# RMS norms streamed chunk by chunk: squares, norm sums, normalised output and first projection tile overlapped with the phases on either side

A Trainium2 kernel in raw Bass, reviewed for correctness before it was run.

## The reference

~~~python
import math
import jax, jax.numpy as jnp
from jax import lax
import numpy as np
D_MODEL = 1024
BATCH = 1
SEQ = 256
DEPTH = 2
DEC_BATCH = 8
DEC_SEQ = 1
PAST_LEN = 2048
PAGE_SIZE = 128
N_META = 16
D_A = D_MODEL // 2
S5_GROUP = 16
S5_GROUPS = D_A // S5_GROUP
S5_STATE = 64
DT_MIN = 1e-3
DT_MAX = 1e-1
D_B = D_MODEL // 2
RW_HEAD = 64
RW_HEADS = D_B // RW_HEAD
LORA_W = 64
LORA_A = 64
LORA_G = 128
GN_EPS = 64e-5
P_RW = 3 * D_B + LORA_W + LORA_A + LORA_G
P_IN = D_A + P_RW + 2 * D_MODEL
D_FF = 2816
N_EXPERTS = 8
TOP_K = 2
D_EXPERT = 3584
N_DENSE = (DEPTH + 1) // 2
N_MOE = DEPTH // 2
RMS_EPS = 1e-6
kernel_name = 'hybrid_gated_s5_rwkv7_moe_step'
def rmsnorm(x, g):
    xf = x.astype(jnp.float32)
    y = xf * lax.rsqrt(jnp.mean(xf * xf, axis=-1, keepdims=True) + RMS_EPS)
    return (y * g.astype(jnp.float32)).astype(x.dtype)
def swiglu(h, w1, w3, w2):
    return (jax.nn.silu(h @ w1) * (h @ w3)) @ w2
def moe_ffn(h, w_router, w1, w3, w2):
    logits = (h @ w_router).astype(jnp.float32)
    top_v, top_i = lax.top_k(logits, TOP_K)
    gates = jax.nn.softmax(top_v, axis=-1)
    combine = jnp.sum(jax.nn.one_hot(top_i, N_EXPERTS, dtype=jnp.float32) * gates[..., None], axis=-2)
    combine = combine.astype(h.dtype)
    out = jnp.zeros_like(h)
    for e in range(N_EXPERTS):
        out = out + combine[..., e:e + 1] * swiglu(h, w1[e], w3[e], w2[e])
    return out
def _cplx_affine_combine(e1, e2):
    a1r, a1i, b1r, b1i = e1
    a2r, a2i, b2r, b2i = e2
    return (a1r * a2r - a1i * a2i,
            a1r * a2i + a1i * a2r,
            a2r * b1r - a2i * b1i + b2r,
            a2r * b1i + a2i * b1r + b2i)
def s5_branch(u, x0_re, x0_im, lam_re, lam_im, log_dt, b_re, b_im, c_re, c_im, d_skip, w_glu1, w_glu2):
    f32 = jnp.float32
    bsz, t_len, _ = u.shape
    uf = u.astype(f32).reshape(bsz, t_len, S5_GROUPS, S5_GROUP)
    lr = lam_re.astype(f32)
    li = lam_im.astype(f32)
    dt = jnp.exp(log_dt.astype(f32))[:, None]
    mag = jnp.exp(lr * dt)
    ab_re = mag * jnp.cos(li * dt)
    ab_im = mag * jnp.sin(li * dt)
    den = lr * lr + li * li
    q_re = ((ab_re - 1.0) * lr + ab_im * li) / den
    q_im = (ab_im * lr - (ab_re - 1.0) * li) / den
    bu_re = jnp.einsum('btgc,gpc->btgp', uf, b_re.astype(f32))
    bu_im = jnp.einsum('btgc,gpc->btgp', uf, b_im.astype(f32))
    bb_re = q_re * bu_re - q_im * bu_im
    bb_im = q_re * bu_im + q_im * bu_re
    x0r = x0_re.astype(f32)
    x0i = x0_im.astype(f32)
    bb_re = bb_re.at[:, 0].add(ab_re * x0r - ab_im * x0i)
    bb_im = bb_im.at[:, 0].add(ab_re * x0i + ab_im * x0r)
    a_re = jnp.broadcast_to(ab_re, (1, t_len) + ab_re.shape)
    a_im = jnp.broadcast_to(ab_im, (1, t_len) + ab_im.shape)
    _, _, xs_re, xs_im = lax.associative_scan(_cplx_affine_combine, (a_re, a_im, bb_re, bb_im), axis=1)
    y = (jnp.einsum('btgp,gcp->btgc', xs_re, c_re.astype(f32))
         - jnp.einsum('btgp,gcp->btgc', xs_im, c_im.astype(f32))
         + d_skip.astype(f32).reshape(S5_GROUPS, S5_GROUP) * uf)
    y = jax.nn.gelu(y.reshape(bsz, t_len, D_A)).astype(u.dtype)
    out = (y @ w_glu1) * jax.nn.sigmoid(y @ w_glu2)
    return out, xs_re[:, -1], xs_im[:, -1]
def rwkv7_branch(p, shift0, s0, mu, w0, w_up, a0, a_up, g_up, k_k, k_a, r_k, gn_g, gn_b, w_bo):
    f32 = jnp.float32
    bsz, t_len, _ = p.shape
    prev = jnp.concatenate([shift0[:, None].astype(p.dtype), p[:, :-1]], axis=1)
    z = (p + (prev - p) * mu).astype(f32)
    o1, o2, o3 = D_B, 2 * D_B, 3 * D_B
    o4 = o3 + LORA_W
    o5 = o4 + LORA_A
    r = z[..., :o1]
    k = z[..., o1:o2]
    v = z[..., o2:o3]
    zw = z[..., o3:o4]
    za = z[..., o4:o5]
    zg = z[..., o5:]
    w_log = -jax.nn.softplus(-(w0 + jnp.tanh(zw) @ w_up)) - 0.5
    decay = jnp.exp(-jnp.exp(w_log))
    a = jax.nn.sigmoid(a0 + za @ a_up)
    g = jax.nn.sigmoid(zg) @ g_up
    def heads(t):
        return t.reshape(bsz, t_len, RW_HEADS, RW_HEAD)
    kk = heads(k * k_k)
    kk = kk / jnp.maximum(jnp.linalg.norm(kk, axis=-1, keepdims=True), 1e-12)
    k = k * (1.0 + (a - 1.0) * k_a)
    rh, kh, vh, wh, ah = heads(r), heads(k), heads(v), heads(decay), heads(a)
    def tm(t):
        return jnp.swapaxes(t, 0, 1)
    def step(s, inp):
        r_t, w_t, k_t, v_t, kk_t, a_t = inp
        sa = jnp.einsum('bhvk,bhk->bhv', s, -kk_t)
        s = (s * w_t[:, :, None, :]
             + sa[..., None] * (kk_t * a_t)[:, :, None, :]
             + v_t[..., None] * k_t[:, :, None, :])
        return s, jnp.einsum('bhvk,bhk->bhv', s, r_t)
    s_fin, o = lax.scan(step, s0.astype(f32), (tm(rh), tm(wh), tm(kh), tm(vh), tm(kk), tm(ah)))
    o = tm(o)
    mean = jnp.mean(o, axis=-1, keepdims=True)
    var = jnp.mean(jnp.square(o - mean), axis=-1, keepdims=True)
    o = ((o - mean) * lax.rsqrt(var + GN_EPS)).reshape(bsz, t_len, D_B) * gn_g + gn_b
    bonus = (jnp.sum(rh * kh * r_k, axis=-1, keepdims=True) * vh).reshape(bsz, t_len, D_B)
    out = ((o + bonus) * g).astype(p.dtype) @ w_bo
    return out, s_fin, p[:, -1].astype(f32)
def trunk(x, s5_re0, s5_im0, rw_s0, rw_sh0, W):
    new_re, new_im, new_s, new_sh = [], [], [], []
    o_a = D_A
    o_b = D_A + P_RW
    o_c = o_b + D_MODEL
    for l in range(DEPTH):
        h = rmsnorm(x, W['norm_mix'][l])
        proj = h @ W['w_in'][l]
        ya, xr, xi = s5_branch(proj[..., :o_a], s5_re0[l], s5_im0[l],
                               W['s5_lam_re'][l], W['s5_lam_im'][l], W['s5_log_dt'][l],
                               W['s5_b_re'][l], W['s5_b_im'][l], W['s5_c_re'][l], W['s5_c_im'][l],
                               W['s5_d'][l], W['s5_glu1'][l], W['s5_glu2'][l])
        yb, s_fin, sh = rwkv7_branch(proj[..., o_a:o_b], rw_sh0[l], rw_s0[l],
                                     W['rw_mu'][l], W['rw_w0'][l], W['rw_w_up'][l], W['rw_a0'][l],
                                     W['rw_a_up'][l], W['rw_g_up'][l], W['rw_k_k'][l], W['rw_k_a'][l],
                                     W['rw_r_k'][l], W['rw_gn_g'][l], W['rw_gn_b'][l], W['rw_w_bo'][l])
        m = (jax.nn.sigmoid(proj[..., o_b:o_c]) * ya.astype(x.dtype)
             + jax.nn.sigmoid(proj[..., o_c:]) * yb.astype(x.dtype))
        x = x + m @ W['w_out'][l]
        h2 = rmsnorm(x, W['norm_ffn'][l])
        j = l // 2
        if l % 2 == 0:
            x = x + swiglu(h2, W['ffn_w1'][j], W['ffn_w3'][j], W['ffn_w2'][j])
        else:
            x = x + moe_ffn(h2, W['moe_router'][j], W['moe_w1'][j], W['moe_w3'][j], W['moe_w2'][j])
        new_re.append(xr)
        new_im.append(xi)
        new_s.append(s_fin)
        new_sh.append(sh)
    y = rmsnorm(x, W['norm_final'])
    return (y, jnp.stack(new_re), jnp.stack(new_im), jnp.stack(new_s), jnp.stack(new_sh))
def setup_inputs(seed: int = 0) -> dict:
    key = jax.random.key(seed)
    ks = list(jax.random.split(key, 48))
    it = iter(ks)
    f32 = jnp.float32
    def nrm(shape, scale):
        return scale * jax.random.normal(next(it), shape, f32)
    def unif(shape, lo, hi):
        return jax.random.uniform(next(it), shape, f32, lo, hi)
    G, P, C, H, N = S5_GROUPS, S5_STATE, S5_GROUP, RW_HEADS, RW_HEAD
    lam_im_base = jnp.broadcast_to(math.pi * jnp.arange(P, dtype=f32), (DEPTH, G, P))
    return {
        'x_prompt': nrm((BATCH, SEQ, D_MODEL), 1.0),
        'x_sample': nrm((DEC_BATCH, DEC_SEQ, D_MODEL), 1.0),
        'state_s5_re': nrm((DEPTH, DEC_BATCH, G, P), 0.5),
        'state_s5_im': nrm((DEPTH, DEC_BATCH, G, P), 0.5),
        'state_rwkv': nrm((DEPTH, DEC_BATCH, H, N, N), 0.2),
        'state_shift': nrm((DEPTH, DEC_BATCH, P_RW), 1.0),
        'meta_tokens': nrm((N_META, D_MODEL), 1.0),
        'norm_mix': 1.0 + nrm((DEPTH, D_MODEL), 0.05),
        'w_in': nrm((DEPTH, D_MODEL, P_IN), D_MODEL ** -0.5),
        's5_lam_re': -0.5 + nrm((DEPTH, G, P), 0.01),
        's5_lam_im': lam_im_base + nrm((DEPTH, G, P), 0.01),
        's5_log_dt': unif((DEPTH, G), math.log(DT_MIN), math.log(DT_MAX)),
        's5_b_re': nrm((DEPTH, G, P, C), (2 * C) ** -0.5),
        's5_b_im': nrm((DEPTH, G, P, C), (2 * C) ** -0.5),
        's5_c_re': nrm((DEPTH, G, C, P), (2 * P) ** -0.5),
        's5_c_im': nrm((DEPTH, G, C, P), (2 * P) ** -0.5),
        's5_d': nrm((DEPTH, D_A), 1.0),
        's5_glu1': nrm((DEPTH, D_A, D_MODEL), D_A ** -0.5),
        's5_glu2': nrm((DEPTH, D_A, D_MODEL), D_A ** -0.5),
        'rw_mu': unif((DEPTH, P_RW), 0.0, 1.0),
        'rw_w0': -2.0 + nrm((DEPTH, D_B), 0.5),
        'rw_w_up': nrm((DEPTH, LORA_W, D_B), 0.1),
        'rw_a0': nrm((DEPTH, D_B), 0.1),
        'rw_a_up': nrm((DEPTH, LORA_A, D_B), 0.5 * LORA_A ** -0.5),
        'rw_g_up': nrm((DEPTH, LORA_G, D_B), LORA_G ** -0.5),
        'rw_k_k': 0.85 + nrm((DEPTH, D_B), 0.05),
        'rw_k_a': 1.0 + nrm((DEPTH, D_B), 0.05),
        'rw_r_k': nrm((DEPTH, H, N), 0.1),
        'rw_gn_g': 1.0 + nrm((DEPTH, D_B), 0.05),
        'rw_gn_b': nrm((DEPTH, D_B), 0.02),
        'rw_w_bo': nrm((DEPTH, D_B, D_MODEL), D_B ** -0.5),
        'w_out': nrm((DEPTH, D_MODEL, D_MODEL), D_MODEL ** -0.5),
        'norm_ffn': 1.0 + nrm((DEPTH, D_MODEL), 0.05),
        'ffn_w1': nrm((N_DENSE, D_MODEL, D_FF), D_MODEL ** -0.5),
        'ffn_w3': nrm((N_DENSE, D_MODEL, D_FF), D_MODEL ** -0.5),
        'ffn_w2': nrm((N_DENSE, D_FF, D_MODEL), D_FF ** -0.5),
        'moe_router': nrm((N_MOE, D_MODEL, N_EXPERTS), D_MODEL ** -0.5),
        'moe_w1': nrm((N_MOE, N_EXPERTS, D_MODEL, D_EXPERT), D_MODEL ** -0.5),
        'moe_w3': nrm((N_MOE, N_EXPERTS, D_MODEL, D_EXPERT), D_MODEL ** -0.5),
        'moe_w2': nrm((N_MOE, N_EXPERTS, D_EXPERT, D_MODEL), D_EXPERT ** -0.5),
        'norm_final': 1.0 + nrm((D_MODEL,), 0.05),
    }
def reference(x_prompt, x_sample, state_s5_re, state_s5_im, state_rwkv, state_shift,
              meta_tokens, norm_mix, w_in, s5_lam_re, s5_lam_im, s5_log_dt, s5_b_re, s5_b_im,
              s5_c_re, s5_c_im, s5_d, s5_glu1, s5_glu2, rw_mu, rw_w0, rw_w_up, rw_a0, rw_a_up,
              rw_g_up, rw_k_k, rw_k_a, rw_r_k, rw_gn_g, rw_gn_b, rw_w_bo, w_out, norm_ffn,
              ffn_w1, ffn_w3, ffn_w2, moe_router, moe_w1, moe_w3, moe_w2, norm_final):
    W = dict(norm_mix=norm_mix, w_in=w_in, s5_lam_re=s5_lam_re, s5_lam_im=s5_lam_im,
             s5_log_dt=s5_log_dt, s5_b_re=s5_b_re, s5_b_im=s5_b_im, s5_c_re=s5_c_re,
             s5_c_im=s5_c_im, s5_d=s5_d, s5_glu1=s5_glu1, s5_glu2=s5_glu2, rw_mu=rw_mu,
             rw_w0=rw_w0, rw_w_up=rw_w_up, rw_a0=rw_a0, rw_a_up=rw_a_up, rw_g_up=rw_g_up,
             rw_k_k=rw_k_k, rw_k_a=rw_k_a, rw_r_k=rw_r_k, rw_gn_g=rw_gn_g, rw_gn_b=rw_gn_b,
             rw_w_bo=rw_w_bo, w_out=w_out, norm_ffn=norm_ffn, ffn_w1=ffn_w1, ffn_w3=ffn_w3,
             ffn_w2=ffn_w2, moe_router=moe_router, moe_w1=moe_w1, moe_w3=moe_w3,
             moe_w2=moe_w2, norm_final=norm_final)
    f32 = jnp.float32
    bsz = x_prompt.shape[0]
    meta = jnp.broadcast_to(meta_tokens.astype(x_prompt.dtype)[None], (bsz, N_META, D_MODEL))
    xp = jnp.concatenate([meta, x_prompt], axis=1)
    z_re = jnp.zeros((DEPTH, bsz, S5_GROUPS, S5_STATE), f32)
    z_s = jnp.zeros((DEPTH, bsz, RW_HEADS, RW_HEAD, RW_HEAD), f32)
    z_sh = jnp.zeros((DEPTH, bsz, P_RW), f32)
    yp, p_re, p_im, p_rw, p_sh = trunk(xp, z_re, z_re, z_s, z_sh, W)
    ys, s_re, s_im, s_rw, s_sh = trunk(x_sample, state_s5_re, state_s5_im, state_rwkv, state_shift, W)
    return (yp[:, N_META:], ys, p_re, p_im, p_rw, p_sh, s_re, s_im, s_rw, s_sh)
_drawn_inputs = setup_inputs
def setup_inputs(seed=0):
    import zlib
    import numpy as np
    out = dict(_drawn_inputs(seed))
    spreads = {}
    factors = {}
    for name, (base, spread) in spreads.items():
        noise = np.random.default_rng([zlib.crc32(name.encode()), seed]).standard_normal(out[name].shape)
        drawn = base * np.exp(spread * noise) if base else spread * noise
        out[name] = __import__('jax').numpy.asarray(drawn.astype(out[name].dtype))
    for name, factor in factors.items():
        out[name] = (out[name] * factor).astype(out[name].dtype)
    return out
~~~

## The kernel before

This version passed the check below.

Parts that the change does not touch are left out, as marked.

~~~python
import math
from contextlib import ExitStack
import numpy as np
import concourse.bass as bass
from concourse import mybir
ALU = mybir.AluOpType
ACT = mybir.ActivationFunctionType
AX = mybir.AxisListType
F32 = mybir.dt.float32
I32 = mybir.dt.int32
U32 = mybir.dt.uint32
F32R = mybir.dt.float32r
P = 128
DEPTH = 2
D = 1024
DC = D // P
N_META = 16
TP = 272
NS = 8
T = TP + NS
G5, S5P, S5C = 32, 64, 16
DA = G5 * S5C
CA = DA // P
JT = G5 * S5P // P
LEVELS = 9
H, N = 8, 64
DB = H * N
CB = DB // P
PRW = 3 * DB + 64 + 64 + 128
CR = PRW // P
PIN = DA + PRW + 2 * D
CIN = PIN // P
DFF = 2816
CF = DFF // P
E = 8
DE = 3584
FW = 256
NG = DE // FW
CAP = 128
CH = 32
TILES = [(0, 128, [(32 * c, 32) for c in range(4)]),
         (128, 128, [(32 * c, 32) for c in range(4)]),
         (256, 24, [(0, 16)] + [(16 + b, 1) for b in range(NS)])]
MAXC = 9
SLOT = 2048
RING = 7
WIN_TILES = [2] * 15 + [1] * 4
S_WIN, S_GLU, S_WBO, S_WOUT = len(WIN_TILES), 4, 2, 4
S_MIX = S_WIN + S_GLU + S_WBO + S_WOUT
S_FUP, S_FDOWN = CF, DC * CF // 16
S_DENSE = 2 * S_MIX + S_FUP + S_FDOWN
S_EXPERT = 3 * NG
assert S_DENSE % RING == 0 and S_EXPERT % RING == 0
MIX_AT = [0, S_MIX + S_FUP + S_FDOWN]
FFN_AT = S_MIX
PV = {}
# ... lines 57 to 61 left out
PVW = _at
EPS_RMS, EPS_GN = 1e-6, 64e-5
TWO_PI = 2 * math.pi
# ... lines 65 to 67 left out
ROUND = 12582912.0
PI_IN = 3.1415925
SPLIT = 3
# ... lines 71 to 78 left out
ORDER = expert_slots()
SLOT_OF = {k: n for n, k in enumerate(ORDER)}
UP_DONE_BY = {min(SLOT_OF["w3", g] + SPLIT, S_EXPERT - 1): g for g in range(NG)}
TURNED_BY = {SLOT_OF["w1", g + 1] + SPLIT: g for g in range(NG - 1)}
def build(nc, a, debug=None):
    with ExitStack() as ctx:
        def sb(name, shape, dt=F32):
            return ctx.enter_context(nc.sbuf_tensor(name, shape, dt))
        def sem(name):
            return ctx.enter_context(nc.semaphore(name))
# ... lines 89 to 120 left out
        pools = [ctx.enter_context(nc.psum_tensor(f"bank{i}", [P, 512], F32)) for i in range(8)]
# ... lines 122 to 128 left out
            names = "abcd"[:len(shape)]
            return v.rearrange(f"p ({' '.join(names)}) -> p {' '.join(names)}",
                               **{k: s for k, s in zip(names[1:], shape[1:])})
        gate = ar(0, 2 * DC, T)
        h = ar(4480, DC, T)
        u = ar(6720, CA, T)
        s5_b = ar(7840, CA, 2, P)
        s5_c = ar(8864, JT, 2, 32)
        lora_up = ar(9888, 2, DB)
        prow = ar(10912, CR, T + 1)
        z = ar(14848, CR, T)
        sq = ar(14848, DC, T)
        s5x = ar(18768, 4, 2, T)
        y5 = ar(21008, CA, T)
        glu_s = ar(18768, 2, T)
        F0 = 20512
        small = ar(22128, 18, DEPTH * JT)
        kr = ar(F0, CB, 2, T)
        beta, chi, beta_e, chi_e, gg, bonus = (ar(F0 + CB * T * (2 + i), CB, T) for i in range(6))
        tmp = [ar(10912 + 1120 * i, CB, T) for i in range(3)] + [ar(4480 + 1120 * i, CB, T) for i in range(2)]
        o_t = z[:, 4:8, :]
        gpre, hst = ar(18208, CB, MAXC, N), ar(4480, CB, MAXC, N)
        rt, ov = ar(14848, CB, P), ar(15360, CB, P)
        v_bd, be_bd, nx_bd = (ar(4480 + CB * MAXC * N + 2304 * i, 2, 2, MAXC, N) for i in range(3))
        PAIR_BUFFERS = ("am", "pm", "a2", "p2", "e1", "e2", "xk", "yk", "zk", "poff", "akt", "mbt", "mkt")
        PAIR_TOKENS = ("v_tok", "be_tok", "ch_tok")
        h_f = ar(10912, DC, T)
        silu_s, act_f = ar(6720, 2, T), ar(7280, 2, T)
        h_hi, h_lo = half("h_hi", 4480, DC, T), half("h_lo", 2048, DC, T)
        act_hi, act_lo = half("act_hi", 10912, CF, T), half("act_lo", 17072, CF, T)
        fw_hi = [half(f"fw_hi{i}", at, SLOT) for i, at in enumerate((0, 25280))]
        fw_lo = [half(f"fw_lo{i}", at, SLOT) for i, at in enumerate((23232, 27328))]
        zcar = ar(14300, CB, N)
        route = ar(14560, 12, 3, E)
        chosen, weight, place = (ar(18124 + 30 * i, 3, E + 2) for i in range(3))
        w_hi = [half(f"w_hi{i}", at, SLOT) for i, at in enumerate((0, 18240, 22336))]
        w_lo = [half(f"w_lo{i}", at, SLOT) for i, at in enumerate((2048, 20288, 24384))]
        he_hi, he_lo = half("he_hi", 26432, DC, CAP), half("he_lo", 27456, DC, CAP)
        at_hi, at_lo = half("at_hi", 28480, 2, 2 * CAP), half("at_lo", 6720, 2, 2 * CAP)
# ... lines 168 to 172 left out
        names = ["first_in", "consts", "small_w", "s0_in", "shift_out", "s5_out", "rw_out", "y_stored", "final_out",
                 "norm_sq", "norm_ps", "norm_rt", "h_ready", "x_ready",
                 "disc_exp1", "disc_ang", "disc_exp2", "disc_done",
                 "proj_ps", "proj_out", "pad_zero",
                 "act_quad", "act_oct", "zcar_out", "place_moved", "bu_ps", "bu_q", "bu_used", "scan_done", "y5_ps", "y5_mix", "y5_done",
                 "lora_ps", "lora_in", "lora_out", "z_diff", "z_mu", "ka_one", "bonus_rk", "kk_out", "ka_out", "kp_out", "exps_inverse", "z_ready", "kk_sq", "kk_ps", "kk_norm", "cum_ready",
# ... lines 179 to 183 left out
                 "z_ps", "z_out", "zs_ps", "zs_out", "o_ps", "o_out", "o_mean_ps", "o_cent", "o_sq",
                 "o_var_ps", "o_std", "o_ready", "bo_ps", "bo_out", "wo_ps", "wo_out",
                 "h_hi_out", "h_split", "up_ps", "up_silu", "act_ready", "act_hi_out", "act_split",
                 "ffn_hi", "down_slot", "down_ps", "down_out",
                 "logit_ps", "logit_out", "gates_in", "gates_out", "ht_ps", "ht_out", "count_in",
                 "count_ps", "count_out", "hi_ready", "slot_done", "selp_ready", "selw_ready", "ga_ps", "ga_hi", "ga_lo",
                 "mw_ps", "mw_out", "eup_silu", "eup_act", "et_ps", "et_hi", "et_lo", "ey_out", "em_ps", "em_out",
                 "weights_used", "dve_step", "n_ready"]
        S = {n: sem(n) for n in names}
        slot_in = [sem(f"slot_in{i}") for i in range(RING)]
        nconsts = [0]
        block = ctx.enter_context(nc.Block())
        def slot(n):
            return ring[:, n % RING, :]
        def pair_buffers(l):
            base = MIX_AT[l] + S_WIN
            views = {}
            for i, name in enumerate(PAIR_BUFFERS):
                at = slot(base + i // 4)[:, i % 4 * 512:(i % 4 + 1) * 512]
                views[name] = at.rearrange("p (i a t) -> p i a t", i=2, a=2)
            for i, name in enumerate(PAIR_TOKENS):
                at = slot(base + 3)[:, 512 + i * 256:512 + (i + 1) * 256]
                views[name] = at.rearrange("p (i a k) -> p i a k", i=2, a=2)
            return views
        FIRST = [(x, "x"), (lam, "lam"), (ones, "ones"), (eps, "eps"), (pv, "pv")]
        CONSTS = [(blk, "blk"), (ident, "ident"), (before, "before"), (iota, "iota"),
                  (masks, "masks"), (masks_s, "masks_s"), (sel_c, "sel_c"), (sel_s, "sel_s"),
                  (keep, "keep"), (nfin, "nfin"), (x0, "x0"), (shift0, "shift0"), (router, "router")]
        N_FIRST, N_CONST = 16 * len(FIRST), 16 * len(CONSTS)
# ... lines 213 to 291 left out
        PAIRS = 3 * CB // 2
        NU = 2 * PAIRS
        @block.tensor
        def _(pe):
            def mm(out, lhsT, rhs, start=True, stop=True, **k):
                return nc.tensor.matmul(out, lhsT, rhs, start=start, stop=stop, **k)
            def products(out, pairs, done, release=False):
                for i, (w, r) in enumerate(pairs):
                    ins = mm(out, w, r, i == 0, i == len(pairs) - 1)
                    if i == 0 and release:
                        ins.then_inc(S["weights_used"], 1)
                if done is not None:
                    ins.then_inc(S[done], 1)
            def give_back():
                pe.nop().then_inc(S["weights_used"], 1)
            def arrived(n):
                pe.wait_ge(slot_in[n % RING], 16 * (n // RING + 1))
            def norm(i):
                pe.wait_ge(S["norm_sq"], i + 1)
                for c in range(DC):
                    last = mm(pools[0][:, 0:T], ones[:], sq[:, c, :], c == 0, c == DC - 1)
                last.then_inc(S["norm_ps"], 1)
            def proj_tile(l, n, at):
                s, j = at
                if j == 0:
                    arrived(s)
                if n >= 3:
                    pe.wait_ge(S["proj_out"], CIN * l + n - 2)
                w = slot(s).rearrange("p (j k m) -> p j k m", j=2, k=DC)
                products(pools[n % 3][:, 0:T], [(w[:, j, k, :], h[:, k, :]) for k in range(DC)], "proj_ps",
                         release=j == 0 and n > 0)
            def bu_tile(l, j):
                aa, b = j // 4, j % 4
                if j == 0:
                    pe.wait_ge(S["small_w"], 48 * (l + 1))
                    pe.wait_ge(S["proj_out"], CIN * l + CA)
                if j >= 2:
                    pe.wait_ge(S["bu_used"], JT * l + j - 1)
                for c in range(2):
                    last = mm(pools[4 + 2 * (j % 2) + c][:, 0:T], s5_b[32 * b:32 * b + 32, aa, c, :],
                              u[32 * b:32 * b + 32, aa, :])
                last.then_inc(S["bu_ps"], 1)
            def y5_tile(l, j):
                aa, b = j // 4, j % 4
                pe.wait_ge(S["scan_done"], JT * l + j + 1)
                if b == 0 and j:
                    pe.wait_ge(S["y5_mix"], CA * l + aa)
                for c in range(2):
# ... lines 340 to 527 left out
            def finish_rwkv(l):
# ... lines 529 to 539 left out
                for n in range(DC):
# ... lines 541 to 546 left out
                    products(pools[n % 4][:, 0:T], [(w[:, n % 4, k, :], o_t[:, k, :]) for k in range(CB)], "bo_ps",
                             release=n == 4)
                base += S_WBO
                pe.wait_ge(S["bo_out"], DC * (l + 1))
                give_back()
                for n in range(DC):
                    s = base + n // 2
                    if n % 2 == 0:
                        arrived(s)
                    if n >= 4:
                        pe.wait_ge(S["wo_out"], DC * l + n - 3)
                    w = slot(s).rearrange("p (j k m) -> p j k m", j=2, k=DC)
                    products(pools[4 + n % 4][:, 0:T], [(w[:, n % 2, k, :], gate[:, k, :]) for k in range(DC)], "wo_ps",
                             release=n % 2 == 0 and n > 0)
                pe.wait_ge(S["wo_out"], DC * (l + 1))
                give_back()
            def mix(l):
                norm(2 * l)
                pe.wait_ge(S["h_ready"], 2 * l + 1)
                pe.wait_ge(S["consts"], N_CONST)
                at, n = [], 0
                for s, k in enumerate(WIN_TILES):
                    at += [(MIX_AT[l] + s, j) for j in range(k)]
                for n in range(CA):
                    proj_tile(l, n, at[n])
                n = CA
                for j in range(JT):
                    bu_tile(l, j)
                    for _ in range(2):
                        if n < CIN:
                            proj_tile(l, n, at[n])
# ... lines 578 to 586 left out
                bonus_sums(l)
                for m in range(3):
                    for f0 in range(0, CB, 2):
                        pair(l, m, f0)
                    chain(l, m)
                finish_rwkv(l)
            def split_products(out, w, r, start, stop):
                (wh, wl), (rh, rl) = w, r
                mm(out, wh, rh, start, False)
                mm(out, wh, rl, False, False)
                return mm(out, wl, rh, False, stop)
            def ffn():
                norm(1)
                pe.wait_ge(S["h_split"], 1)
                for n in range(CF):
                    pe.wait_ge(S["weights_used"], FFN_AT + n + 1)
                    if n >= 2:
                        pe.wait_ge(S["act_ready"], n - 1)
                    w_h, w_l = (t[n % 2].rearrange("p (c k m) -> p c k m", c=2, k=DC) for t in (fw_hi, fw_lo))
                    for c in range(2):
                        for k in range(DC):
                            last = split_products(pools[2 * (n % 2) + c][:, 0:T], (w_h[:, c, k, :], w_l[:, c, k, :]),
                                                  (h_hi[:, k, :], h_lo[:, k, :]), k == 0, k == DC - 1)
                    last.then_inc(S["up_ps"], 1)
                for n in range(DC):
                    if n >= 4:
                        pe.wait_ge(S["down_out"], n - 3)
                    for k in range(CF):
                        b = n * CF + k
                        s = CF + b // 16
                        if b % 16 == 0:
                            pe.wait_ge(S["weights_used"], FFN_AT + s + 1)
                        if n == 0:
                            pe.wait_ge(S["act_split"], k + 1)
                        q = slice((b % 16) * P, (b % 16 + 1) * P)
                        last = split_products(pools[4 + n % 4][:, 0:T], (fw_hi[s % 2][:, q], fw_lo[s % 2][:, q]),
                                              (act_hi[:, k, :], act_lo[:, k, :]), k == 0, k == CF - 1)
                        if k == CF - 1:
                            last.then_inc(S["down_ps"], 1)
                        elif b % 16 == 15:
                            last.then_inc(S["down_slot"], 1)
                pe.wait_ge(S["down_out"], DC)
            def routing():
                norm(3)
                pe.wait_ge(S["h_ready"], 4)
                for m, (t0, nt, _) in enumerate(TILES):
                    for k in range(DC):
                        last = mm(pools[1][0:nt, m * E:(m + 1) * E], h[:, k, t0:t0 + nt], router[:, k, :], k == 0, k == DC - 1)
                last.then_inc(S["logit_ps"], 1)
                for m, (t0, nt, _) in enumerate(TILES):
                    for half in range(2):
                        n = 2 * m + half
                        if n >= 4:
                            pe.wait_ge(S["ht_out"], n - 3)
                        for j in range(4):
                            last = nc.tensor.transpose(pools[4 + n % 4][0:nt, j * P:(j + 1) * P],
                                                       h[:, 4 * half + j, t0:t0 + nt], ident[:])
                        last.then_inc(S["ht_ps"], 1)
                pe.wait_ge(S["count_in"], 1)
                for m, (t0, nt, _) in enumerate(TILES):
                    o = pools[2][0:nt, m * E:(m + 1) * E]
                    for mp in range(m):
                        mm(o, ones[:, 0:nt], chosen[:, mp, 1:E + 1], mp == 0, False)
                    mm(o, before[0:nt, 0:nt], chosen[0:nt, m, 1:E + 1], m == 0, True)
                for m, (t0, nt, _) in enumerate(TILES):
                    last = mm(pools[2][:, 3 * E:4 * E], ones[0:nt, :], chosen[0:nt, m, 1:E + 1], m == 0, m == 2)
                last.then_inc(S["count_ps"], 1)
            def gather(k, half_):
                for j in range(4):
                    for m, (t0, nt, _) in enumerate(TILES):
                        last = mm(pools[7 - half_][:, j * P:(j + 1) * P],
                                  h_tok[0:nt, m, (4 * half_ + j) * P:(4 * half_ + j + 1) * P],
# ... lines 659 to 736 left out
            ffn()
            mix(1)
            routing()
            experts()
            norm(4)
        @block.scalar
        def _(ac):
            for t, n in CONSTS:
                ac.dma_start(t[:], a[n]).then_inc(S["consts"], 16)
            def fn(out, in_, func, **k):
                return nc.scalar.activation(out, in_, func, **k)
            def norm(i):
                if i:
                    ac.wait_ge(S["x_ready"], i)
                fn(sq, x[:], ACT.Square).then_inc(S["norm_sq"], 1)
                ac.wait_ge(S["norm_ps"], i + 1)
                fn(rstd[:, 0, :], pools[0][:, 0:T], ACT.Sqrt, scale=1.0 / D, bias=eps[:, 0:1]).then_inc(S["norm_rt"], 1)
            def proj_out(l, n):
                ac.wait_ge(S["proj_ps"], CIN * l + n + 1)
                src = pools[n % 3][:, 0:T]
                if n < CA:
                    ins = fn(u[:, n, :], src, ACT.Identity)
                elif n < CA + CR:
                    ins = fn(prow[:, n - CA, 1:T + 1], src, ACT.Identity)
                else:
                    ins = fn(gate[:, n - CA - CR, :], src, ACT.Sigmoid)
                ins.then_inc(S["proj_out"], 1)
            def bu_out(l, j):
# ... lines 765 to 768 left out
                for c in range(2):
                    ins = fn(s5x[:, j % 4, c, :], pools[4 + 2 * (j % 2) + c][:, 0:T], ACT.Identity, scale=q)
                ins.then_inc(S["bu_q"], 1)
            def mix(l):
                if l:
                    norm(2 * l)
                for n in range(CA):
                    proj_out(l, n)
# ... lines 777 to 829 left out
                ac.wait_ge(S["o_cent"], l + 1)
                fn(tmp[1], o_t, ACT.Square).then_inc(S["o_sq"], 1)
                ac.wait_ge(S["o_var_ps"], l + 1)
                for f in range(CB):
                    ins = fn(tmp[0][:, f, :], pools[4 + f][:, 0:T], ACT.Sqrt, scale=1.0 / N, bias=eps[:, 1:2])
                ins.then_inc(S["o_std"], 1)
            def pair(l, m, f0):
# ... lines 837 to 847 left out
                for i in range(2):
                    ac.wait_ge(S["sq_ps"], n_u + i + 1)
                    fn(w["a2"][0:nt, i, :, 0:nt], heads(0, i, 4)[:, 0:2, 0:nt], ACT.Identity)
                    fn(w["p2"][0:nt, i, :, 0:nt], heads(0, i, 4)[:, 2:4, 0:nt], ACT.Identity)
                    fn(w["xk"][0:nt, i, :, N:P], pools[1 + 4 * i][0:nt, 0:P].rearrange("p (a k) -> p a k", a=2), ACT.Identity)\
                        .then_inc(S["sq_out"], 1)
                for i in range(2):
                    ac.wait_ge(S["quad_ps"], n_u + i + 1)
                    fn(w["am"][0:nt, i, :, 0:nt], heads(2, i, 4)[:, 0:2, 0:nt], ACT.Identity)
                    fn(w["pm"][0:nt, i, :, 0:nt], heads(2, i, 4)[:, 2:4, 0:nt], ACT.Identity).then_inc(S["act_quad"], 1)
                for i in range(2):
                    ac.wait_ge(S["oct_ps"], n_u + i + 1)
                    fn(w["a2"][0:nt, i, :, 0:nt], heads(1, i, 2)[:, :, 0:nt], ACT.Identity).then_inc(S["act_oct"], 1)
                for i in range(2):
                    ac.wait_ge(S["y_ps"], n_u + i + 1)
                    fn(w["yk"][0:nt, i], heads(0, i, 2), ACT.Identity).then_inc(S["y_out"], 1)
                for i in range(2):
                    ac.wait_ge(S["off_ps"], n_u + i + 1)
                    fn(w["zk"][0:nt, i], heads(3, i, 2), ACT.Identity).then_inc(S["off_out"], 1)
                for i in range(2):
                    f = f0 + i
                    ac.wait_ge(S["ro_ps"], n_u + i + 1)
                    if len(chunks) > 8:
                        fn(hst[:, f, 8, :], pools[4 * i][:, P:P + N], ACT.Identity)
                    fn(ov[:, f, 0:nt], pools[4 * i][:, 0:nt], ACT.Identity).then_inc(S["ov_out"], 1)
                    ac.wait_ge(S["gh_ps"], n_u + i + 1)
                    n = min(8, len(chunks))
                    fn(hst[:, f, 0:n, :], pools[3 + 4 * i][:, 0:n * N].rearrange("p (c v) -> p c v", c=n), ACT.Identity)\
                        .then_inc(S["h_out"], 1)
            def ffn():
                norm(1)
                ac.wait_ge(S["h_ready"], 2)
                fn(h_hi, h_f, ACT.Identity).then_inc(S["h_hi_out"], 1)
                for n in range(S_FUP + S_FDOWN + 2):
                    m = n - 2
                    if 0 <= m < CF:
                        ac.wait_ge(S["up_ps"], m + 1)
                        fn(silu_s[:, m % 2, :], pools[2 * (m % 2)][:, 0:T], ACT.Silu).then_inc(S["up_silu"], 1)
                    if n < S_FUP + S_FDOWN:
                        k = FFN_AT + n
                        ac.wait_ge(slot_in[k % RING], 16 * (k // RING + 1))
                        if m >= CF:
                            ac.wait_ge(S["down_slot"], m - CF + 1)
                        fn(fw_hi[n % 2], slot(k), ACT.Identity).then_inc(S["ffn_hi"], 1)
                    if 0 <= m < CF:
                        ac.wait_ge(S["act_ready"], m + 1)
                        fn(act_hi[:, m, :], act_f[:, m % 2, :], ACT.Identity).then_inc(S["act_hi_out"], 1)
            def routing():
                norm(3)
                for m, (t0, nt, _) in enumerate(TILES):
                    for half in range(2):
                        n = 2 * m + half
                        ac.wait_ge(S["ht_ps"], n + 1)
                        fn(h_tok[0:nt, m, 512 * half:512 * half + 512], pools[4 + n % 4][0:nt, :], ACT.Identity)\
                            .then_inc(S["ht_out"], 1)
                ac.wait_ge(S["gates_in"], 1)
                fn(route[:, 6, :, 0:2], route[:, 5, :, 0:2], ACT.Sigmoid).then_inc(S["gates_out"], 1)
            def gather_out(k, half_):
                ac.wait_ge(S["ga_ps"], k * 2 + (half_ + 1))
                fn(he_hi[:, 4 * half_:4 * half_ + 4, :], pools[7 - half_][:].rearrange("p (c s) -> p c s", c=4),
                   ACT.Identity).then_inc(S["ga_hi"], 1)
            def weights_to_rows(k):
                ac.wait_ge(S["mw_ps"], k + 1)
                fn(mix_w, pools[6][:, 0:T], ACT.Identity).then_inc(S["mw_out"], 1)
            def y_out():
                fn(y_e[:, 0:512], pools[4][:], ACT.Identity)
                fn(y_e[:, 512:1024], pools[5][:], ACT.Identity).then_inc(S["ey_out"], 1)
            def expert(i, k):
                def high(n):
                    ac.wait_ge(slot_in[n % RING], (i * (S_EXPERT // RING) + (S_DENSE // RING + n // RING + 1)) * 16)
                    ac.wait_ge(S["slot_done"], i * S_EXPERT + (n + 1))
                    fn(w_hi[n % SPLIT], slot(n), ACT.Identity).then_inc(S["hi_ready"], 1)
                for n in range(S_EXPERT):
                    if n == 2:
# ... lines 922 to 937 left out
            def turned_out(i, g):
                ac.wait_ge(S["et_ps"], i * NG + (g + 1))
                fn(at_hi[:, g % 2, :], pools[2 + g % 2][:, 0:2 * P], ACT.Identity).then_inc(S["et_hi"], 1)
            def one_pass(i0, k0):
                gather_out(k0, 0)
# ... lines 943 to 957 left out
            ac.wait_ge(S["first_in"], N_FIRST)
            norm(0)
            fn(small[:, 2, :], lam[:, 2, :], ACT.Exp).then_inc(S["disc_exp1"], 1)
            ac.wait_ge(S["disc_ang"], 1)
# ... lines 962 to 967 left out
            experts()
            norm(4)
        @block.vector
        def _(dve):
# ... lines 972 to 974 left out
                steps[0] += 1
                ins.then_inc(S["dve_step"], 1)
                dve.wait_ge(S["dve_step"], steps[0])
            def col(l, name, i):
                c0 = PV[name][0]
                return pv[:, l, c0 + i:c0 + i + 1]
            def norm(i, gains, out):
                dve.wait_ge(S["norm_rt"], i + 1)
                step(v.reciprocal(rstd[:, 1, :], rstd[:, 0, :]))
                for c in range(DC):
                    ins = v.scalar_tensor_tensor(out=out[:, c, :], in0=x[:, c, :], scalar=gains[:, c:c + 1],
                                                 in1=rstd[:, 1, :], op0=ALU.mult, op1=ALU.mult)
                ins.then_inc(S["h_ready"], 1)
            def discretise():
                s = lambda i: small[:, i, :]
                lr, li = lam[:, 0, :], lam[:, 1, :]
                tt, ts = v.tensor_tensor, v.tensor_scalar
                dve.wait_ge(S["disc_exp1"], 1)
                step(tt(s(4), lr, s(2), ALU.mult))
                step(tt(s(9), li, s(2), ALU.mult))
                step(ts(s(10), s(9), 1 / TWO_PI, ROUND, ALU.mult, ALU.add))
                step(ts(s(10), s(10), ROUND, None, ALU.subtract))
                for c in (C1, C2, C3):
                    step(v.scalar_tensor_tensor(out=s(9), in0=s(10), scalar=-c, in1=s(9), op0=ALU.mult, op1=ALU.add))
                step(ts(s(7), s(9), -PI_IN, PI_IN, ALU.max, ALU.min))
# ... lines 1000 to 1010 left out
                step(v.reciprocal(s(12), s(12)))
                step(ts(s(13), ar_, 1.0, None, ALU.subtract))
                step(tt(s(14), s(13), lr, ALU.mult))
                step(tt(s(15), ai_, li, ALU.mult))
# ... lines 1015 to 1040 left out
            def scan_pair(l, j0):
                stt = v.scalar_tensor_tensor
                X = [s5x[:, (j0 + i) % 4] for i in range(2)]
# ... lines 1044 to 1094 left out
            def mix(l):
# ... lines 1096 to 1180 left out
                for n in range(DC):
                    dve.wait_ge(S["wo_ps"], DC * l + n + 1)
                    tt(x[:, n, :], x[:, n, :], pools[4 + n % 4][:, 0:T], ALU.add).then_inc(S["wo_out"], 1)
                dve.wait_ge(S["wo_out"], DC * (l + 1))
                v.nop().then_inc(S["x_ready"], 1)
            def pair(l, m, f0):
# ... lines 1187 to 1255 left out
                for i in range(2):
                    f = f0 + i
                    dve.wait_ge(S["ro_ps"], n_u + i + 1)
                    if ncn > 8:
                        tt(gpre[:, f, 8, :], gpre[:, f, 8, :], pools[1 + 4 * i][:, P:P + N], ALU.subtract)
                    tt(rt[:, f, 0:nt], kr[:, f, 1, t0:t0 + nt], pools[1 + 4 * i][:, 0:nt], ALU.subtract).then_inc(S["ro_out"], 1)
                    dve.wait_ge(S["gh_ps"], n_u + i + 1)
                    n = min(8, ncn)
                    tt(gpre[:, f, 0:n, :], gpre[:, f, 0:n, :],
                       pools[2 + 4 * i][:, 0:n * N].rearrange("p (c v) -> p c v", c=n), ALU.subtract).then_inc(S["gh_out"], 1)
            def chain(l, m):
                tt = v.tensor_tensor
                t0, nt, chunks = TILES[m]
                dve.wait_ge(S["h_out"], NU * l + CB * (m + 1))
                dve.wait_ge(S["ov_out"], NU * l + CB * (m + 1))
                seq = 4 if m < 2 else 1
                for c in range(seq):
                    n_c = 9 * l + 4 * m + c
                    dve.wait_ge(S["z_ps"], n_c + 1)
                    for par in range(2):
                        q = slice(64 * par, 64 * par + 64)
                        ins = tt(hst[q, :, c, :], hst[q, :, c, :],
                                 pools[par][q, 0:CB * N].rearrange("p (f v) -> p f v", f=CB), ALU.add)
                    ins.then_inc(S["z_out"], 1)
                if m == 2:
                    for n in range(H):
                        f, par = n // 2, n % 2
                        q = slice(64 * par, 64 * par + 64)
                        dve.wait_ge(S["zs_ps"], H * l + n + 1)
                        tt(hst[q, f, 1:9, :], hst[q, f, 1:9, :],
                           pools[2 + par][q, :].rearrange("p (b v) -> p b v", b=NS), ALU.add).then_inc(S["zs_out"], 1)
                for n in range(H):
                    f, par = n // 2, n % 2
                    q = slice(64 * par, 64 * par + 64)
                    k = H * (3 * l + m) + n
                    dve.wait_ge(S["o_ps"], k + 1)
                    tt(o_t[q, f, t0:t0 + nt], ov[q, f, 0:nt], pools[4 + par][q, 0:nt], ALU.add).then_inc(S["o_out"], 1)
                if m < 2:
                    dve.wait_ge(S["z_out"], 9 * l + 4 * (m + 1) + l + 1)
                    v.tensor_copy(zcar, hst[:, :, 3, :]).then_inc(S["zcar_out"], 1)
            def ffn():
                dve.wait_ge(S["rw_out"], 16)
                norm(1, pv[:, 0, PV["norm_ffn"][0]:PV["norm_ffn"][0] + DC], h_f)
                dve.wait_ge(S["h_ready"], 2)
                dve.wait_ge(S["h_hi_out"], 1)
                v.tensor_tensor(h_lo, h_f, h_hi.bitcast(F32), ALU.subtract).then_inc(S["h_split"], 1)
                added = 0
                for n in range(S_FUP + S_FDOWN + 2):
                    m = n - 2
                    if 0 <= m < CF:
                        dve.wait_ge(S["up_silu"], m + 1)
                        v.tensor_tensor(act_f[:, m % 2, :], silu_s[:, m % 2, :], pools[2 * (m % 2) + 1][:, 0:T], ALU.mult)\
                            .then_inc(S["act_ready"], 1)
                    while added < DC and (added + 1) * CF <= 16 * (n - 1 - CF):
                        dve.wait_ge(S["down_ps"], added + 1)
                        v.tensor_tensor(x[:, added, :], x[:, added, :], pools[4 + added % 4][:, 0:T], ALU.add)\
                            .then_inc(S["down_out"], 1)
                        added += 1
                    if n < S_FUP + S_FDOWN:
                        dve.wait_ge(S["ffn_hi"], n + 1)
                        v.tensor_tensor(fw_lo[n % 2], slot(FFN_AT + n), fw_hi[n % 2].bitcast(F32), ALU.subtract)\
                            .then_inc(S["weights_used"], 1)
                    if 0 <= m < CF:
                        dve.wait_ge(S["act_hi_out"], m + 1)
                        dve.wait_ge(S["act_ready"], m + 1)
                        v.tensor_tensor(act_lo[:, m, :], act_f[:, m % 2, :], act_hi[:, m, :].bitcast(F32), ALU.subtract)\
                            .then_inc(S["act_split"], 1)
                dve.wait_ge(S["down_out"], DC)
                v.nop().then_inc(S["x_ready"], 1)
            def routing():
# ... lines 1326 to 1336 left out
                step(tt(route[:, 5, :, 0:1], route[:, 3, :, 0:1], route[:, 3, :, 1:2], ALU.subtract))
                tt(route[:, 5, :, 1:2], route[:, 3, :, 1:2], route[:, 3, :, 0:1], ALU.subtract).then_inc(S["gates_in"], 1)
                for m in range(3):
                    for i in range(2):
# ... lines 1341 to 1364 left out
            def gather_out(k, half_):
                dve.wait_ge(S["ga_hi"], k * 2 + (half_ + 1))
                q = slice(4 * half_, 4 * half_ + 4)
                v.tensor_tensor(he_lo[:, q, :], pools[7 - half_][:].rearrange("p (c s) -> p c s", c=4),
                                he_hi[:, q, :].bitcast(F32), ALU.subtract).then_inc(S["ga_lo"], 1)
            def act_out(i, g):
                dve.wait_ge(S["eup_silu"], i * NG + (g + 1))
                v.tensor_tensor(act_e[:, g % 2, :], sil_e[:, g % 2, :], pools[g % 2][:, FW:2 * FW], ALU.mult)\
                    .then_inc(S["eup_act"], 1)
            def turned_out(i, g):
                dve.wait_ge(S["et_hi"], i * NG + (g + 1))
                v.tensor_tensor(at_lo[:, g % 2, :], pools[2 + g % 2][:, 0:2 * P], at_hi[:, g % 2, :].bitcast(F32),
                                ALU.subtract).then_inc(S["et_lo"], 1)
            def combine_out(k):
                for c in range(DC):
# ... lines 1380 to 1411 left out
            def experts():
                one_pass(0, 0, 0)
                npass = dve.value_load(n_int[0:1, 0:1], min_val=1, max_val=3)
                with dve.If(npass > 1):
                    with dve.Fori(1, npass) as p:
                        v.tensor_scalar(place, place, float(CAP), None, ALU.subtract).then_inc(S["place_moved"], 1)
                        dve.wait_ge(S["place_moved"], p)
                        one_pass(p, p * E, p * (E + 1))
                dve.wait_ge(S["em_out"], npass * (DC * (E + 1)))
                v.nop().then_inc(S["x_ready"], 1)
            dve.wait_ge(S["first_in"], N_FIRST)
            norm(0, pv[:, 0, PV["norm_mix"][0]:PV["norm_mix"][0] + DC], h)
            discretise()
            mix(0)
            ffn()
            mix(1)
            routing()
            experts()
            norm(4, nfin[:], h)
            dve.wait_ge(S["h_ready"], 5)
            v.nop().then_inc(S["final_out"], 1)
def _constants():
    c = {"ones": np.ones((P, P)), "ident": np.eye(P), "iota": np.tile(np.arange(P), (P, 1)),
         "before": np.triu(np.ones((P, P)), 1)}
    i = np.arange(P)
    c["blk"] = (i[:, None] // N == i[None, :] // N) * 1.0
    def masks(chunk, half, r):
        same = chunk[:, None] == chunk[None, :]
        low, up = r[:, None] > r[None, :], r[:, None] < r[None, :]
        half_same = half[:, None] == half[None, :]
        return np.stack([same & half_same & low, same & half_same & up, same & ~half_same & up,
                         same & up, same & (r[:, None] <= r[None, :])], 1) * 1.0
# ... lines 1444 to 1452 left out
    c["keep"] = np.tile(((t % CH != 0) & (t < TP)) * 1.0, (P, 1))
    c["eps"] = np.tile(np.array([EPS_RMS, EPS_GN]), (P, 1))
# ... lines 1455 to 1525 left out
OUTS = {"y": (P, DC, T), "o_shift": (DEPTH, P, CR, 1 + NS), "o_s5": (DEPTH, P, JT, 2, 1 + NS),
# ... lines 1527 to 1535 left out
def kernel(**inputs):
# ... lines 1537 to 1540 left out
    a = {k[:-5]: nc.dram_tensor(k, v.shape, F32, kind="ExternalInput").ap() for k, v in arrays.items()}
    for k, shape in OUTS.items():
        a[k] = nc.dram_tensor(f"{k}_dram", shape, F32, kind="ExternalOutput").ap()
# ... lines 1544 to 1547 left out
~~~

## The change

Each RMS norm used to wait for the whole residual `x`, square it in one instruction, and release its consumers only when all eight chunks of `h` were written. The change handles the norm per 280-column chunk. ScalarE squares chunk c as soon as `wo_out` or `down_out` says it is final, TensorE adds it to the running sum, and VectorE signals `h_ready` per chunk so that the first projection tile and the FFN high/low split can start early. The norm after the mixer moves into `finish_rwkv`. Norm 2 squares into `sq_2`, because the usual `sq` area still holds FFN activations.

~~~diff
--- before.py
+++ after.py
@@ -137,8 +137,9 @@
         lora_up = ar(9888, 2, DB)
         prow = ar(10912, CR, T + 1)
         z = ar(14848, CR, T)
         sq = ar(14848, DC, T)
+        sq_2 = ar(4480, DC, T)
         s5x = ar(18768, 4, 2, T)
         y5 = ar(21008, CA, T)
         glu_s = ar(18768, 2, T)
         F0 = 20512
@@ -194,8 +195,10 @@
         nconsts = [0]
         block = ctx.enter_context(nc.Block())
         def slot(n):
             return ring[:, n % RING, :]
+        def squares(i):
+            return sq_2 if i == 2 else sq
         def pair_buffers(l):
             base = MIX_AT[l] + S_WIN
             views = {}
             for i, name in enumerate(PAIR_BUFFERS):
@@ -306,21 +309,27 @@
                 pe.nop().then_inc(S["weights_used"], 1)
             def arrived(n):
                 pe.wait_ge(slot_in[n % RING], 16 * (n // RING + 1))
             def norm(i):
-                pe.wait_ge(S["norm_sq"], i + 1)
                 for c in range(DC):
-                    last = mm(pools[0][:, 0:T], ones[:], sq[:, c, :], c == 0, c == DC - 1)
+                    pe.wait_ge(S["norm_sq"], DC * i + c + 1)
+                    last = mm(pools[0][:, 0:T], ones[:], squares(i)[:, c, :], c == 0, c == DC - 1)
                 last.then_inc(S["norm_ps"], 1)
             def proj_tile(l, n, at):
                 s, j = at
                 if j == 0:
                     arrived(s)
                 if n >= 3:
                     pe.wait_ge(S["proj_out"], CIN * l + n - 2)
                 w = slot(s).rearrange("p (j k m) -> p j k m", j=2, k=DC)
+                if n == 0:
+                    for k in range(DC):
+                        pe.wait_ge(S["h_ready"], 2 * l * DC + k + 1)
+                        last = mm(pools[0][:, 0:T], w[:, j, k, :], h[:, k, :], k == 0, k == DC - 1)
+                    last.then_inc(S["proj_ps"], 1)
+                    return
                 products(pools[n % 3][:, 0:T], [(w[:, j, k, :], h[:, k, :]) for k in range(DC)], "proj_ps",
-                         release=j == 0 and n > 0)
+                         release=j == 0)
             def bu_tile(l, j):
                 aa, b = j // 4, j % 4
                 if j == 0:
                     pe.wait_ge(S["small_w"], 48 * (l + 1))
@@ -557,13 +566,12 @@
                         pe.wait_ge(S["wo_out"], DC * l + n - 3)
                     w = slot(s).rearrange("p (j k m) -> p j k m", j=2, k=DC)
                     products(pools[4 + n % 4][:, 0:T], [(w[:, n % 2, k, :], gate[:, k, :]) for k in range(DC)], "wo_ps",
                              release=n % 2 == 0 and n > 0)
-                pe.wait_ge(S["wo_out"], DC * (l + 1))
+                norm(1 + 2 * l)
                 give_back()
             def mix(l):
                 norm(2 * l)
-                pe.wait_ge(S["h_ready"], 2 * l + 1)
                 pe.wait_ge(S["consts"], N_CONST)
                 at, n = [], 0
                 for s, k in enumerate(WIN_TILES):
                     at += [(MIX_AT[l] + s, j) for j in range(k)]
@@ -595,17 +603,17 @@
                 mm(out, wh, rh, start, False)
                 mm(out, wh, rl, False, False)
                 return mm(out, wl, rh, False, stop)
             def ffn():
-                norm(1)
-                pe.wait_ge(S["h_split"], 1)
                 for n in range(CF):
                     pe.wait_ge(S["weights_used"], FFN_AT + n + 1)
                     if n >= 2:
                         pe.wait_ge(S["act_ready"], n - 1)
                     w_h, w_l = (t[n % 2].rearrange("p (c k m) -> p c k m", c=2, k=DC) for t in (fw_hi, fw_lo))
                     for c in range(2):
                         for k in range(DC):
+                            if n == 0 and c == 0 and k % 4 == 0:
+                                pe.wait_ge(S["h_split"], k // 4 + 1)
                             last = split_products(pools[2 * (n % 2) + c][:, 0:T], (w_h[:, c, k, :], w_l[:, c, k, :]),
                                                   (h_hi[:, k, :], h_lo[:, k, :]), k == 0, k == DC - 1)
                     last.then_inc(S["up_ps"], 1)
                 for n in range(DC):
@@ -624,12 +632,10 @@
                         if k == CF - 1:
                             last.then_inc(S["down_ps"], 1)
                         elif b % 16 == 15:
                             last.then_inc(S["down_slot"], 1)
-                pe.wait_ge(S["down_out"], DC)
             def routing():
-                norm(3)
-                pe.wait_ge(S["h_ready"], 4)
+                pe.wait_ge(S["h_ready"], 4 * DC)
                 for m, (t0, nt, _) in enumerate(TILES):
                     for k in range(DC):
                         last = mm(pools[1][0:nt, m * E:(m + 1) * E], h[:, k, t0:t0 + nt], router[:, k, :], k == 0, k == DC - 1)
                 last.then_inc(S["logit_ps"], 1)
@@ -745,11 +751,16 @@
                 ac.dma_start(t[:], a[n]).then_inc(S["consts"], 16)
             def fn(out, in_, func, **k):
                 return nc.scalar.activation(out, in_, func, **k)
             def norm(i):
-                if i:
+                if i == 4:
                     ac.wait_ge(S["x_ready"], i)
-                fn(sq, x[:], ACT.Square).then_inc(S["norm_sq"], 1)
+                for c in range(DC):
+                    if i in (1, 3):
+                        ac.wait_ge(S["wo_out"], DC * (i // 2) + c + 1)
+                    if i == 2:
+                        ac.wait_ge(S["down_out"], c + 1)
+                    fn(squares(i)[:, c, :], x[:, c, :], ACT.Square).then_inc(S["norm_sq"], 1)
                 ac.wait_ge(S["norm_ps"], i + 1)
                 fn(rstd[:, 0, :], pools[0][:, 0:T], ACT.Sqrt, scale=1.0 / D, bias=eps[:, 0:1]).then_inc(S["norm_rt"], 1)
             def proj_out(l, n):
                 ac.wait_ge(S["proj_ps"], CIN * l + n + 1)
@@ -875,10 +886,11 @@
                     fn(hst[:, f, 0:n, :], pools[3 + 4 * i][:, 0:n * N].rearrange("p (c v) -> p c v", c=n), ACT.Identity)\
                         .then_inc(S["h_out"], 1)
             def ffn():
                 norm(1)
-                ac.wait_ge(S["h_ready"], 2)
-                fn(h_hi, h_f, ACT.Identity).then_inc(S["h_hi_out"], 1)
+                for q in (slice(0, DC // 2), slice(DC // 2, DC)):
+                    ac.wait_ge(S["h_ready"], DC + q.stop)
+                    fn(h_hi[:, q], h_f[:, q], ACT.Identity).then_inc(S["h_hi_out"], 1)
                 for n in range(S_FUP + S_FDOWN + 2):
                     m = n - 2
                     if 0 <= m < CF:
                         ac.wait_ge(S["up_ps"], m + 1)
@@ -983,9 +995,9 @@
                 step(v.reciprocal(rstd[:, 1, :], rstd[:, 0, :]))
                 for c in range(DC):
                     ins = v.scalar_tensor_tensor(out=out[:, c, :], in0=x[:, c, :], scalar=gains[:, c:c + 1],
                                                  in1=rstd[:, 1, :], op0=ALU.mult, op1=ALU.mult)
-                ins.then_inc(S["h_ready"], 1)
+                    ins.then_inc(S["h_ready"], 1)
             def discretise():
                 s = lambda i: small[:, i, :]
                 lr, li = lam[:, 0, :], lam[:, 1, :]
                 tt, ts = v.tensor_tensor, v.tensor_scalar
@@ -1295,11 +1307,12 @@
                     v.tensor_copy(zcar, hst[:, :, 3, :]).then_inc(S["zcar_out"], 1)
             def ffn():
                 dve.wait_ge(S["rw_out"], 16)
                 norm(1, pv[:, 0, PV["norm_ffn"][0]:PV["norm_ffn"][0] + DC], h_f)
-                dve.wait_ge(S["h_ready"], 2)
-                dve.wait_ge(S["h_hi_out"], 1)
-                v.tensor_tensor(h_lo, h_f, h_hi.bitcast(F32), ALU.subtract).then_inc(S["h_split"], 1)
+                dve.wait_ge(S["h_ready"], 2 * DC)
+                for i, q in enumerate((slice(0, DC // 2), slice(DC // 2, DC))):
+                    dve.wait_ge(S["h_hi_out"], i + 1)
+                    v.tensor_tensor(h_lo[:, q], h_f[:, q], h_hi[:, q].bitcast(F32), ALU.subtract).then_inc(S["h_split"], 1)
                 added = 0
                 for n in range(S_FUP + S_FDOWN + 2):
                     m = n - 2
                     if 0 <= m < CF:
@@ -1427,9 +1440,9 @@
             mix(1)
             routing()
             experts()
             norm(4, nfin[:], h)
-            dve.wait_ge(S["h_ready"], 5)
+            dve.wait_ge(S["h_ready"], 5 * DC)
             v.nop().then_inc(S["final_out"], 1)
 def _constants():
     c = {"ones": np.ones((P, P)), "ident": np.eye(P), "iota": np.tile(np.arange(P), (P, 1)),
          "before": np.triu(np.ones((P, P)), 1)}
~~~

## The check

The check is the build for the chip, then a run in the instruction-level simulator with its race detector on. The run must end, and the outputs must be finite and agree with the reference within bounds. The ways it can end:

A. it passes
B. a data race: two accesses to the same memory (SBUF, PSUM or DRAM) that nothing orders, a PSUM bank conflict among them
C. a semaphore race: a wait that different increments can meet, or an increment or clear that is not ordered with a wait and can change what the wait sees
D. deadlock or hang: instructions wait on each other for ever, whether the build finds the cycle, the simulator stops, or the run times out
E. NaN or inf turns up in an output or on the way
F. wrong values: finite, but they differ from the reference by more than the check allows
G. a read of memory that was never written or still holds another tile's data, or an access out of bounds
H. the build refuses the kernel: no space, an operand or instruction that the hardware rules do not allow, or a check of the builder such as low-precision accumulation
I. the chip stops the program with an error

## The review, before the run

**Counts.**
- `norm_sq` now rises by 8 per norm, and TensorE waits for `DC * i + c + 1`.
- `h_ready` rises by 8 per norm. The waits are `2 * l * DC + k + 1` (1..8 and 17..24), `DC + q.stop` (12, 16), `2 * DC`, `4 * DC` and `5 * DC`, and all match.
- `h_hi_out` and `h_split` each reach 2, and the up product waits for 1 at k=0 and 2 at k=4.
- `wo_out` for norms 1 and 3 is waited at 1..8 and 9..16. `down_out` is waited at 1..8.
- `x_ready` still reaches 4 before norm 4.

**`sq_2` at 4480..6720.** It lies on `h_hi` and `h`. ScalarE has waited for every `up_ps`, so TensorE is done with `h_hi`. VectorE rewrites `h` only after `norm_rt`, which follows `norm_ps`. Safe. The old `sq` (14848..17088) would have overlapped `act_hi` and `act_lo`, so the move is needed.

**`sq` for norms 1 and 3.** It lies on `z`/`o_t`/`rt`/`ov`. Their last reader is the `bo` product, which precedes the `wo` products in TensorE order and so precedes `wo_out`. Safe.

**PSUM.**
- Bank 0 in `finish_rwkv` was drained before `bo_out` reached `DC * (l + 1)`. In `ffn`, the `act_split` waits cover its Silu reads.
- Dropping the final `down_out` wait is covered: `norm_sq` 24 implies `down_out` 8.
- The first projection tile overwrites bank 0 only after `h_ready`, hence after the Sqrt read it.

**`h_hi`, `h_lo`, `h_f`.** The `rw_out` wait still precedes VectorE's norm 1, so `hst` is stored before ScalarE writes `h_hi`. `act_hi` overwrites `h_f` only after `up_ps`, which follows both `h_split` increments. Safe.

**Slot release in the projection.** Tile n=0 returns without a release, as before, and `release=j == 0` is otherwise equivalent.

**`weights_used`, the least trusted place.** At this handover it has two producers: TensorE in the mixer (matmul releases and `pe.nop()`, as in `give_back`) and VectorE in `ffn` (the `fw_lo` subtract).

S_MIX = 19 + 4 + 2 + 4 = 29, so the `give_back` that ends layer 0 is increment 29 and VectorE's first FFN increment should be 30. Previously the nop came before norm 1's matmuls. The chain nop → matmuls → `norm_ps` → `norm_rt` → VectorE then put 29 before 30.

Now the order is `norm(1 + 2 * l)` and then `give_back()`. The last matmul signals `norm_ps`, and the nop follows it. Nothing VectorE waits for before its first FFN increment comes after that nop:
- `norm_rt`, `h_ready` and `h_hi_out` derive from `norm_ps`.
- `ffn_hi` 1 needs only slot 29 loaded. With seven ring slots, that needs slot 22 free, which is a count of about 23.
- `ffn_hi` 2 needs slot 30, a count of about 24.
- The first link back to TensorE after the nop is `up_ps` 1, used at n=2.

VectorE's first two increments are therefore unordered with the nop. The weight loader is not shown, but the ring implies a wait of 29 before loading slot 35 over slot 28. That count can be 28 plus the nop or 28 plus VectorE's increment, and a wait of 30 is equally ambiguous. The real timing favours the nop, and slot 28's matmuls are complete by then, so values would survive. A detector that judges by order should still object.

The same swap in layer 1 looks closed. ScalarE waits for `ht_ps`, which TensorE raises after the nop, before expert work starts.

**Deadlock.** Norm 1 on TensorE waits for ScalarE, then VectorE's `wo_out`, then earlier `wo_ps`. None of these needs the delayed `give_back`. No cycle found.

**Numerics and shapes.** The same sums run in the same order, and the slices keep their shapes. Nothing new is read unwritten.

A 0.25, B 0.07, C 0.58, D 0.04, E 0.01, F 0.02, G 0.01, H 0.01, I 0.01

Forecast: C.

## The result

The version failed with a semaphore race.

~~~text
SemaphoreRace: DVE (I-12188) increments semaphore 235:weights_used from 29 to 30 and is not ordered after SP (I-15404)'s wait for it >= 29, which can be met by PE (I-2110) (incremented it to 29) and also by this update: on hardware the wait may pass after either.
~~~

## The repair

A later version passed the same check. Against the failing version:

~~~diff
--- before.py
+++ after.py
@@ -307,18 +307,20 @@
                     ins.then_inc(S[done], 1)
             def give_back():
                 pe.nop().then_inc(S["weights_used"], 1)
             def arrived(n):
                 pe.wait_ge(slot_in[n % RING], 16 * (n // RING + 1))
             def norm(i):
                 for c in range(DC):
                     pe.wait_ge(S["norm_sq"], DC * i + c + 1)
                     last = mm(pools[0][:, 0:T], ones[:], squares(i)[:, c, :], c == 0, c == DC - 1)
+                    if c == 0 and i in (1, 3):
+                        last.then_inc(S["weights_used"], 1)
                 last.then_inc(S["norm_ps"], 1)
             def proj_tile(l, n, at):
                 s, j = at
                 if j == 0:
                     arrived(s)
                 if n >= 3:
                     pe.wait_ge(S["proj_out"], CIN * l + n - 2)
                 w = slot(s).rearrange("p (j k m) -> p j k m", j=2, k=DC)
                 if n == 0:
@@ -562,19 +564,18 @@
                     s = base + n // 2
                     if n % 2 == 0:
                         arrived(s)
                     if n >= 4:
                         pe.wait_ge(S["wo_out"], DC * l + n - 3)
                     w = slot(s).rearrange("p (j k m) -> p j k m", j=2, k=DC)
                     products(pools[4 + n % 4][:, 0:T], [(w[:, n % 2, k, :], gate[:, k, :]) for k in range(DC)], "wo_ps",
                              release=n % 2 == 0 and n > 0)
                 norm(1 + 2 * l)
-                give_back()
             def mix(l):
                 norm(2 * l)
                 pe.wait_ge(S["consts"], N_CONST)
                 at, n = [], 0
                 for s, k in enumerate(WIN_TILES):
                     at += [(MIX_AT[l] + s, j) for j in range(k)]
                 for n in range(CA):
                     proj_tile(l, n, at[n])
                 n = CA
~~~

## Which parts matter

Each of these was run through the same check:

- only the part of the repair at lines 316 to 316 (from `last.then_inc(S["norm_ps"], 1)`) of the failing version: failed with a semaphore race ("SemaphoreRace: PE (I-2110) increments semaphore 235:weights_used from 29 to 30 and is not ordered after SP (I-15404)'s wait for it >= 29, which can be met by PE (I-2095) (incremented it to 29) and also by this update: on hardware the wait may pass after either.")
- only the part of the repair at lines 571 to 571 (from `give_back()`) of the failing version: deadlocked ("DeadlockException: Deadlock detected! / simulate(): machine quiescent with 48 timeline(s) still parked — deadlock: /   core 0 I-12376: parked on SemWait { wait: SyncWait { sync_type: semaphore, id: 207, ant_name: Some("down_ps"), wait_mode: sem_ge_imm, wait_value: Some(8), wait_reg: None }, receive_overhead_ns: 7 }")

## Why

**The fault.** It comes from the new order at the end of `finish_rwkv`: `norm(1 + 2 * l)` and then `give_back()`. In layer 0 the mixer accounts for `S_MIX` = 19 + 4 + 2 + 4 = 29 releases of `weights_used`. The last is the `pe.nop()` in `give_back`. The next producer is VectorE, whose `fw_lo` subtracts in `ffn` each add one, starting with 30.

Before the change, the nop stood ahead of norm 1's matmuls. After it, the last matmul raises `norm_ps` first and the nop follows. `norm_ps` lets ScalarE raise `norm_rt`. That leads VectorE through `h_ready`, `h_hi_out` and `ffn_hi` to its first subtract. Nothing on that path comes after the nop, so increments 29 (TensorE) and 30 (VectorE) are unordered. The tool says this: SP's wait for 29 can be met by PE I-2110 and also by DVE I-12188.

The instruction numbers agree. In the first partial run, I-2095 takes the count to 29. Eight norm matmuls with seven waits between them occupy 2095 to 2109 if each takes one number, so 2110 is the nop.

**The repair.** The release moves to norm 1's first matmul (`c == 0 and i in (1, 3)`), and the `give_back()` after the norm goes. That matmul stands before the one that raises `norm_ps`, and matmuls complete in program order (the Trainium skill, "TensorE: Matmul & The Clock Gate"). So 29 precedes everything VectorE does after `norm_rt`. The `wo` products that read the last slot also stand earlier in TensorE's order, so the slot really is free at that point. This is a cure, and it keeps the chunked overlap.

**Both lines are needed.**
- With only the added increment, TensorE releases twice. The matmul I-2095 gives 29 and the nop I-2110 gives 30. No wait between them depends on I-2095 completing. The nop runs on the sequencer and may fire while the matmul is in flight (the Trainium skill, "PSUM — Partial Sum Buffer"). Again two updates can meet the wait for 29. The count would also be one too high afterwards.
- With only the removal, the count is one too low. `ffn` uses 22 + 11 = 33 slots, so VectorE brings it to 28 + 33 = 61. In its down loop TensorE reaches block b = 160 (n = 7, k = 6, s = 32), where it waits for 29 + 32 + 1 = 62, ahead of the matmul that raises the eighth `down_ps`. VectorE made its last subtract in trip n = 32 and waits for `down_ps` 8 in trip n = 34. It has nothing more to give, and TensorE cannot go on. That matches the parked wait on `down_ps` with value 8.

The other edits of the change remain in the version that passed: `sq_2`, the per-chunk waits, the early return in `proj_tile` and the split of `h_hi` and `h_lo`. None of them is the cause.

**Not settled.** SP's loader is among the lines left out, so which load waits for 29 is inferred from the ring (slot 35 over slot 28). No run separates layer 1 (`i == 3`) from layer 0. Restoring the `wo_out` wait and the nop ahead of the norm should also pass, at the cost of overlap; not run.

## On a chip

By the code shown, probably only the checker objects. VectorE reaches its first increment only after `norm_ps`, when the `wo` products have finished with the last mixer slot, so whichever update makes the count 29 or 30, the slots it frees are no longer read. This rests on the code and on in-order matmul completion from the skill page; the loader's own lines are not shown.

## The review in hindsight

The review was right and named both the mechanism and the letter. The deciding step was to ask what separates two producers of one counter: "Nothing VectorE waits for before its first FFN increment comes after that nop". It computed `S_MIX` = 29 and inferred a wait for 29 in the unseen loader, and the tool named exactly that wait and the step from 29 to 30.

It said a wait of 30 is "equally ambiguous"; the tool reported only the wait for 29, and no run tests the other. Its statement that the same swap in layer 1 "looks closed" is likewise untested, because the run stopped at layer 0 and the repair changes both layers together. Its remark that values would survive agrees with the code.

## What to carry to other kernels

When a counting semaphore passes from one engine to another, find the chain of waits that puts the first engine's last increment before the second engine's first. Moving a trailing increment past the instruction that starts this chain can break the handover even when the totals are unchanged. Check that the release sits on an instruction that completes after the last read of what it frees and before the handover signal, and that the old one goes in the same edit: here keeping both raced and dropping both deadlocked. Without a wait or drain ahead of it that covers them, a nop's increment does not mark the completion of the matmuls before it.
